# The ring of diagonal weight tiles for the PEER value products is lengthened and split over two SBUF regions

A Trainium2 kernel in raw Bass, reviewed for correctness before it was run.

## The reference

~~~python
import math
import jax, jax.numpy as jnp
from jax import lax
import numpy as np
D_MODEL = 1024
BATCH = 1
SEQ = 256
DEPTH = 1
HEAD_DIM = 64
D_MIX = D_MODEL
MOBA_HEADS = 8
MOBA_BLOCK = 256
MOBA_TOPK = 3
DIFF_HEADS = 4
DIFF_V_DIM = 2 * HEAD_DIM
Q_BLOCK = 128
MOBA_W = MOBA_HEADS * HEAD_DIM
DIFF_QK_W = DIFF_HEADS * 2 * HEAD_DIM
DIFF_V_W = DIFF_HEADS * DIFF_V_DIM
PROJ_COLS = 3 * MOBA_W + 2 * DIFF_QK_W + DIFF_V_W
SPLITS = (MOBA_W, 2 * MOBA_W, 3 * MOBA_W, 3 * MOBA_W + DIFF_QK_W, 3 * MOBA_W + 2 * DIFF_QK_W)
PEER_HEADS = 8
PEER_N_KEYS = 128
PEER_N_EXPERTS = PEER_N_KEYS * PEER_N_KEYS
PEER_D_QUERY = 256
PEER_D_HALF = PEER_D_QUERY // 2
PEER_TOPK = 16
PEER_CHUNK = 128
RMS_EPS = 1e-6
kernel_name = 'hybrid_moba_diffattn_peer_layer'
def rms_norm(x, g):
    xf = x.astype(jnp.float32)
    y = xf * lax.rsqrt(jnp.mean(xf * xf, axis=-1, keepdims=True) + RMS_EPS)
    return (y * g.astype(jnp.float32)).astype(x.dtype)
def alibi_slopes(n):
    return jnp.asarray(2.0 ** (-8.0 * np.arange(1, n + 1) / n), dtype=jnp.float32)
def lambda_init_fn(layer):
    return 0.8 - 0.6 * math.exp(-0.3 * layer)
def split_heads(t, n, dh):
    b, s, _ = t.shape
    return t.reshape(b, s, n, dh).transpose(0, 2, 1, 3)
def moba_query_block(q_blk, idx, k_blocks, v_blocks, q_start, slopes):
    n_h, n_q, d = q_blk.shape
    kk = idx.shape[-1]
    scale = d ** -0.5
    pos_q = q_start + jnp.arange(n_q, dtype=jnp.int32)
    own = q_start // MOBA_BLOCK
    blk_off = jnp.arange(MOBA_BLOCK, dtype=jnp.int32)
    h_ix = jnp.arange(n_h)[:, None, None]
    k_sel = k_blocks[h_ix, idx]
    v_sel = v_blocks[h_ix, idx]
    pos_sel = idx[..., None] * MOBA_BLOCK + blk_off
    s_sel = jnp.einsum('hqd,hqkjd->hqkj', q_blk, k_sel).astype(jnp.float32) * scale
    s_sel = s_sel - slopes[:, None, None, None] * (pos_q[None, :, None, None] - pos_sel).astype(jnp.float32)
    s_sel = jnp.where((idx < own)[..., None], s_sel, -jnp.inf)
    k_own = lax.dynamic_index_in_dim(k_blocks, own, axis=1, keepdims=False)
    v_own = lax.dynamic_index_in_dim(v_blocks, own, axis=1, keepdims=False)
    dist_own = pos_q[:, None] - (own * MOBA_BLOCK + blk_off)[None, :]
    s_own = jnp.einsum('hqd,hjd->hqj', q_blk, k_own).astype(jnp.float32) * scale
    s_own = s_own - slopes[:, None, None] * dist_own.astype(jnp.float32)
    s_own = jnp.where(dist_own >= 0, s_own, -jnp.inf)
    s = jnp.concatenate([s_sel.reshape(n_h, n_q, kk * MOBA_BLOCK), s_own], axis=-1)
    p = jax.nn.softmax(s, axis=-1).astype(v_own.dtype)
    p_sel = p[..., :kk * MOBA_BLOCK].reshape(n_h, n_q, kk, MOBA_BLOCK)
    p_own = p[..., kk * MOBA_BLOCK:]
    return jnp.einsum('hqkj,hqkjd->hqd', p_sel, v_sel) + jnp.einsum('hqj,hjd->hqd', p_own, v_own)
def moba_attention(q, k, v):
    b, n_h, s, d = q.shape
    nb = -(-s // MOBA_BLOCK)
    kk = min(MOBA_TOPK, nb)
    pad = nb * MOBA_BLOCK - s
    k_blocks = jnp.pad(k, ((0, 0), (0, 0), (0, pad), (0, 0))).reshape(b, n_h, nb, MOBA_BLOCK, d)
    v_blocks = jnp.pad(v, ((0, 0), (0, 0), (0, pad), (0, 0))).reshape(b, n_h, nb, MOBA_BLOCK, d)
    k_mean = jnp.mean(k_blocks.astype(jnp.float32), axis=3)
    gate = jnp.einsum('bhsd,bhnd->bhsn', q.astype(jnp.float32), k_mean)
    pos = jnp.arange(s, dtype=jnp.int32)
    past = jnp.arange(nb, dtype=jnp.int32)[None, :] < (pos // MOBA_BLOCK)[:, None]
    gate = jnp.where(past, gate, -jnp.inf)
    _, sel = lax.top_k(gate, kk)
    nqb = s // Q_BLOCK
    q_r = q.reshape(b, n_h, nqb, Q_BLOCK, d).transpose(0, 2, 1, 3, 4)
    sel_r = sel.reshape(b, n_h, nqb, Q_BLOCK, kk).transpose(0, 2, 1, 3, 4)
    starts = jnp.arange(nqb, dtype=jnp.int32) * Q_BLOCK
    slopes = alibi_slopes(n_h)
    def per_batch(args):
        q_b, sel_b, kb, vb = args
        return lax.map(lambda a: moba_query_block(a[0], a[1], kb, vb, a[2], slopes), (q_b, sel_b, starts))
    out = lax.map(per_batch, (q_r, sel_r, k_blocks, v_blocks))
    return out.transpose(0, 1, 3, 2, 4).reshape(b, s, n_h * d)
def diff_attention(q1, q2, k1, k2, v, lam):
    b, n_h, s, d = q1.shape
    scale = d ** -0.5
    slopes = alibi_slopes(n_h)[:, None, None]
    outs = []
    for i in range(s // Q_BLOCK):
        s0, e = i * Q_BLOCK, (i + 1) * Q_BLOCK
        dist = (jnp.arange(s0, e)[:, None] - jnp.arange(e)[None, :]).astype(jnp.float32)
        bias = jnp.where(dist >= 0, -slopes * dist, -jnp.inf)
        a1 = jax.nn.softmax(jnp.einsum('bhqd,bhkd->bhqk', q1[:, :, s0:e], k1[:, :, :e]).astype(jnp.float32) * scale + bias, axis=-1)
        a2 = jax.nn.softmax(jnp.einsum('bhqd,bhkd->bhqk', q2[:, :, s0:e], k2[:, :, :e]).astype(jnp.float32) * scale + bias, axis=-1)
        a = (a1 - lam * a2).astype(v.dtype)
        outs.append(jnp.einsum('bhqk,bhkd->bhqd', a, v[:, :, :e]))
    return jnp.concatenate(outs, axis=2)
def peer_ffn(x, w_query, sub_keys, u, v):
    b, s, dm = x.shape
    xt = x.reshape(b * s // PEER_CHUNK, PEER_CHUNK, dm)
    def chunk(xc):
        q = (xc @ w_query).reshape(PEER_CHUNK, PEER_HEADS, 2, PEER_D_HALF)
        sc = jnp.einsum('chpd,hpnd->chpn', q, sub_keys).astype(jnp.float32)
        s1, i1 = lax.top_k(sc[:, :, 0], PEER_TOPK)
        s2, i2 = lax.top_k(sc[:, :, 1], PEER_TOPK)
        cand = (s1[..., :, None] + s2[..., None, :]).reshape(PEER_CHUNK, PEER_HEADS, PEER_TOPK * PEER_TOPK)
        cand_idx = (i1[..., :, None] * PEER_N_KEYS + i2[..., None, :]).reshape(PEER_CHUNK, PEER_HEADS, PEER_TOPK * PEER_TOPK)
        best, pos = lax.top_k(cand, PEER_TOPK)
        experts = jnp.take_along_axis(cand_idx, pos, axis=-1)
        g = jax.nn.softmax(best, axis=-1)
        u_sel = u[experts]
        v_sel = v[experts]
        h = jax.nn.gelu(jnp.einsum('cd,chkd->chk', xc, u_sel), approximate=False)
        act = (h.astype(jnp.float32) * g).astype(v_sel.dtype)
        return jnp.einsum('chk,chkd->cd', act, v_sel)
    return lax.map(chunk, xt).reshape(b, s, dm)
def setup_inputs(seed: int = 0) -> dict:
    key = jax.random.key(seed)
    ks = jax.random.split(key, 13)
    f32 = jnp.float32
    def nrm(k, shape, scale):
        return jax.random.normal(k, shape, f32) * scale
    def gain(k, shape):
        return 1.0 + 0.02 * jax.random.normal(k, shape, f32)
    return {
        'x': nrm(ks[0], (BATCH, SEQ, D_MODEL), 1.0),
        'norm1_g': gain(ks[1], (DEPTH, D_MODEL)),
        'w_in': nrm(ks[2], (DEPTH, D_MODEL, PROJ_COLS), D_MODEL ** -0.5),
        'moba_qk_norm_g': gain(ks[3], (DEPTH, 2, HEAD_DIM)),
        'diff_qk_norm_g': gain(ks[4], (DEPTH, 2, HEAD_DIM)),
        'diff_lambda': nrm(ks[5], (DEPTH, 4, HEAD_DIM), 0.1),
        'diff_subln_g': gain(ks[6], (DEPTH, DIFF_V_DIM)),
        'w_out': nrm(ks[7], (DEPTH, D_MIX, D_MODEL), D_MIX ** -0.5),
        'norm2_g': gain(ks[8], (DEPTH, D_MODEL)),
        'peer_w_query': nrm(ks[9], (DEPTH, D_MODEL, PEER_HEADS * PEER_D_QUERY), D_MODEL ** -0.5),
        'peer_sub_keys': nrm(ks[10], (DEPTH, PEER_HEADS, 2, PEER_N_KEYS, PEER_D_HALF), PEER_D_HALF ** -0.5),
        'peer_u': nrm(ks[11], (DEPTH, PEER_N_EXPERTS, D_MODEL), D_MODEL ** -0.5),
        'peer_v': nrm(ks[12], (DEPTH, PEER_N_EXPERTS, D_MODEL), 0.3),
    }
def reference(x, norm1_g, w_in, moba_qk_norm_g, diff_qk_norm_g, diff_lambda, diff_subln_g, w_out, norm2_g, peer_w_query, peer_sub_keys, peer_u, peer_v):
    b, s, _ = x.shape
    for l in range(DEPTH):
        lam_init = lambda_init_fn(l)
        h = rms_norm(x, norm1_g[l])
        proj = h @ w_in[l]
        mq, mk, mv, dq, dk, dv = jnp.split(proj, SPLITS, axis=-1)
        mq = rms_norm(split_heads(mq, MOBA_HEADS, HEAD_DIM), moba_qk_norm_g[l, 0])
        mk = rms_norm(split_heads(mk, MOBA_HEADS, HEAD_DIM), moba_qk_norm_g[l, 1])
        moba_out = moba_attention(mq, mk, split_heads(mv, MOBA_HEADS, HEAD_DIM))
        dq = rms_norm(dq.reshape(b, s, DIFF_HEADS, 2, HEAD_DIM).transpose(0, 2, 3, 1, 4), diff_qk_norm_g[l, 0])
        dk = rms_norm(dk.reshape(b, s, DIFF_HEADS, 2, HEAD_DIM).transpose(0, 2, 3, 1, 4), diff_qk_norm_g[l, 1])
        lam_p = diff_lambda[l].astype(jnp.float32)
        lam = jnp.exp(jnp.dot(lam_p[0], lam_p[1])) - jnp.exp(jnp.dot(lam_p[2], lam_p[3])) + lam_init
        diff_o = diff_attention(dq[:, :, 0], dq[:, :, 1], dk[:, :, 0], dk[:, :, 1], split_heads(dv, DIFF_HEADS, DIFF_V_DIM), lam)
        diff_o = rms_norm(diff_o, diff_subln_g[l]) * (1.0 - lam_init)
        diff_out = diff_o.transpose(0, 2, 1, 3).reshape(b, s, DIFF_V_W)
        x = x + jnp.concatenate([moba_out, diff_out], axis=-1) @ w_out[l]
        x = x + peer_ffn(rms_norm(x, norm2_g[l]), peer_w_query[l], peer_sub_keys[l], peer_u[l], peer_v[l])
    return x
_drawn_inputs = setup_inputs
def setup_inputs(seed=0):
    import zlib
    import numpy as np
    out = dict(_drawn_inputs(seed))
    spreads = {}
    factors = {'moba_qk_norm_g': 5.768, 'diff_qk_norm_g': 3.136, 'diff_subln_g': 3.366, 'norm2_g': 3.195}
    for name, (base, spread) in spreads.items():
        noise = np.random.default_rng([zlib.crc32(name.encode()), seed]).standard_normal(out[name].shape)
        drawn = base * np.exp(spread * noise) if base else spread * noise
        out[name] = __import__('jax').numpy.asarray(drawn.astype(out[name].dtype))
    for name, factor in factors.items():
        out[name] = (out[name] * factor).astype(out[name].dtype)
    return out
~~~

## The kernel before

This version passed the check below.

Parts that the change does not touch are left out, as marked.

~~~python
import math
from contextlib import ExitStack
import concourse.bass as bass
from concourse import mybir
F32 = mybir.dt.float32
F32R = mybir.dt.float32r
U32 = mybir.dt.uint32
BF16 = mybir.dt.bfloat16
ALU = mybir.AluOpType
ACT = mybir.ActivationFunctionType
AX = mybir.AxisListType
P = 128
SEQ = 256
D = 1024
HALVES = SEQ // P
KD = D // P
HEAD = 64
MOBA_HEADS = 8
DIFF_HEADS = 4
COLS = 512
TOPK = 16
PEER_HEADS = 8
N_KEYS = 128
HP = PEER_HEADS * 2
EPS = 1e-6
LAM_INIT = 0.8 - 0.6 * math.exp(-0.3 * 0)
MASKED = -1.0e30
REMOVED = -3.0e38
W_LOADS = 4
W_PARTS = 3
CHUNK = 4 * COLS
PROJ_CHUNKS = 12
SBUF_END = 229344
CAND_ROWS = 17
BLOCK_ORDER = [3, 4, 0, 1, 5, 2]
QK_TURN = {0: 0, 1: 1, 2: 2, 3: 3}
QK_TENSOR = [2, 3, 0, 1]
INSTANCES = MOBA_HEADS + 2 * DIFF_HEADS
U_RING = 10
V_RING = 11
V_START = 13
WIDER = 104
WQ_ALONE = 4
DIAG_RING = 8
GROUP = 4
LAG = 8
ADDED_ROWS = (246, 248, 250, 252, 254)
UNITS = HALVES * PEER_HEADS
GATHERS = UNITS * TOPK
LATE = 10 * TOPK
LOOP_END = 15 * TOPK
GROUPS = GATHERS // GROUP
UNIT_GROUPS = TOPK // GROUP
EIGHT = TOPK // 2
PROBS = 9
PROBS_BANK = [2, 2, 3, 5, 5, 0, 1, 0, 1]
MIXES_READY = {0: 1, 3: 2, 4: 3}
MIX_AFTER = {0: 0, 4: 1, 6: 4}
D_VALUES = [1, 5]
M_VALUES = [3, 9]
M_EXPS = [4, 12]
SK_BANK = [5, 7, 7, 5]
G1, GQK, GSUB = 0, 8, 12
N_GAINS = 13
LATE_GAINS = N_GAINS - KD
def layer(nc, x, norm1_g, w_in, moba_g, diff_g, diff_lambda, subln_g, w_out, norm2_g, w_query, sub_keys,
          peer_u, peer_v, out):
    keep = ExitStack()
    base = (nc.sbuf_base + 31) // 32 * 32
    class Region:
        def __init__(self, at, end=None):
            self.at = at
            self.end = end
        def put(self, name, shape, dt=F32):
            t = nc.alloc_sbuf_tensor_at(name, shape, dt, offset=self.at)
            size = 2 if dt == BF16 else 4
            for n in shape[1:]:
                size *= n
            self.at += (size + 31) // 32 * 32
            assert self.end is None or self.at <= self.end
            return t
    whole = Region(base)
    ident = whole.put("ident", [P, P])
    gains = whole.put("gains", [P, N_GAINS])
    g2_row = whole.put("g2_row", [P, D])
    rows_at = whole.at
    g1_rows = whole.put("g1_rows", [KD, P])
    gain_rows = whole.put("gain_rows", [LATE_GAINS, P])
    lam_in = whole.put("lam_in", [P, 4 * HEAD])
    lam_prod = whole.put("lam_prod", [P, 2, HEAD])
    rows_end = whole.at
    tiny = {}
# ... lines 93 to 118 left out
    h_gelu = whole.put("h_gelu", [P, 4, TOPK])
    act_w = whole.put("act_w", [P, 4, TOPK])
    def block_of(size):
        at = whole.at
        whole.at += size
        assert whole.at <= SBUF_END
        return at
    K = 1024
    xn_at = block_of(16 * K)
# ... lines 128 to 130 left out
    qk_at = block_of(4 * K)
    sq_at = block_of(4 * K)
    skt_at = block_of(8 * K)
    scaled_at = block_of(8 * K)
    bias_at = block_of(8 * K)
    v_at = block_of(8 * K)
    x_at = block_of(8 * K)
    qt_at = block_of(8 * K)
    kt_at = block_of(8 * K)
    normed_at = block_of(4 * K)
    e_at = block_of(8 * K)
    mixed_at = block_of(2 * K)
    probs_at = block_of(4 * K)
    skn_at = block_of(8 * K)
    over = Region(xn_at)
    xn_hi = over.put("xn_hi", [P, KD, SEQ], F32R)
    xn_lo = over.put("xn_lo", [P, KD, SEQ], F32R)
    w_hi = Region(wh_at).put("w_hi", [P, W_PARTS, 4, COLS], F32R)
    w_lo = Region(wl_at).put("w_lo", [P, W_PARTS, 4, COLS], F32R)
    w_raw = Region(wr_at).put("w_raw", [P, W_LOADS, CHUNK])
    qk_raw = Region(qk_at).put("qk_raw", [P, HALVES, COLS])
    squares = Region(sq_at).put("squares", [P, 2, COLS])
    skT = Region(skt_at).put("skT", [P, HP, N_KEYS])
    scaled = Region(scaled_at).put("scaled", [P, HALVES, D])
    bias_t = Region(bias_at).put("bias_t", [P, MOBA_HEADS, SEQ])
    v_sb = Region(v_at).put("v_sb", [P, 2, HALVES, COLS])
    x_sb = Region(x_at).put("x_sb", [P, HALVES, D])
    over = Region(qt_at)
    qt = [over.put(f"qt{h}", [P, 2, 4, P]) for h in range(HALVES)]
    kt = Region(kt_at).put("kt", [P, 2, 4, SEQ])
    normed = Region(normed_at).put("normed", [P, 2, COLS])
    soft = Region(e_at).put("soft", [P, 4, COLS])
    mixed = Region(mixed_at).put("mixed", [P, COLS])
    probsT = Region(probs_at).put("probsT", [P, 2, COLS])
    sk_nat = Region(skn_at).put("sk_nat", [P, HP, P])
    mixT = [Region(skt_at + 4 * K).put("mixT0", [P, KD, P]), Region(xn_at).put("mixT1", [P, KD, P])]
    featT = [Region(normed_at).put("featT0", [P, KD, P]), Region(xn_at + 4 * K).put("featT1", [P, KD, P])]
    scores0 = Region(qk_at).put("scores0", [P, 4, 2, N_KEYS])
    scores1 = Region(bias_at).put("scores1", [P, PEER_HEADS, 2, N_KEYS])
    diag = Region(sq_at).put("diag", [P, DIAG_RING, P])
    wq_at = {0: wh_at, 1: wl_at, **{4 + i: wr_at + 8 * K * i for i in range(4)}}
    wq = {i: [(0, Region(at).put(f"wq{i}", [P, KD, 2 * P]))] for i, at in wq_at.items() if i <= WQ_ALONE}
    wq_rest = Region(wq_at[WQ_ALONE + 1], wr_at + 32 * K).put("wq_rest", [P, KD, (PEER_HEADS - 1 - WQ_ALONE) * 2 * P])
    wq[2] = [(0, Region(x_at, x_at + 4 * K).put("wq2_low", [P, KD // 2, 2 * P])),
             (KD // 2, Region(qt_at, qt_at + 4 * K).put("wq2_high", [P, KD // 2, 2 * P]))]
    wq[3] = [(0, Region(rows_at, rows_end).put("wq3_rows", [P, 2, 2 * P])),
             (2, Region(qk_sums_at, qk_sums_end).put("wq3_sums", [P, 1, 2 * P])),
             (3, whole.put("wq3_free", [P, KD - 3, 2 * P]))]
    assert whole.at <= SBUF_END
    def wq_block(i, k, c):
        if i > WQ_ALONE:
            at = (i - 1 - WQ_ALONE) * 2 * P + c * P
            return wq_rest[:, k, at:at + P]
        first, part = [piece for piece in wq[i] if piece[0] <= k][-1]
        return part[:, k - first, c * P:(c + 1) * P]
    u_at = [w + 8 * K + 4 * K * i for w in (wh_at, wl_at) for i in range(4)] + [xn_at + 8 * K, xn_at + 12 * K]
    u_rows = [Region(at).put(f"u_row{i}", [P, D]) for i, at in enumerate(u_at)]
    u_first = [Region(at).put(f"u_first{i}", [P, D]) for i, at in enumerate((sq_at, scaled_at + 4 * K))]
    def u_row(n):
        return u_first[n] if n < len(u_first) else u_rows[n % U_RING]
    v_row_at = [skn_at, skn_at + 4 * K, qt_at + 4 * K, kt_at, kt_at + 4 * K, e_at, e_at + 4 * K, probs_at, v_at, v_at + 4 * K,
                scaled_at, xn_at, xn_at + 4 * K]
    v_row_at += [at + 4 * K * i for at in wq_at.values() for i in range(2)] + [normed_at, qk_at]
    v_rows = [Region(at).put(f"v_row{i}", [P, D]) for i, at in enumerate(v_row_at)]
    v_place = [0, 1, V_RING, V_RING + 1] + list(range(2, V_RING))
    v_place += [(n - V_START) % V_RING for n in range(V_START, WIDER)]
    ring = [len(v_rows) - 2, len(v_rows) - 1] + v_place[WIDER - V_RING:WIDER]
    v_place += [ring[(n - WIDER) % len(ring)] for n in range(WIDER, LATE)]
    late_places = [V_RING + 2 + i for i in range(12)] + [v_place[LATE - len(ring) + i] for i in range(TOPK - 12)]
    v_place += [late_places[n % TOPK] for n in range(LATE, GATHERS)]
    v_turn = [v_place[:n + 1].count(at) for n, at in enumerate(v_place)]
    def v_row(n):
        return v_rows[v_place[n]]
    def v_before(n):
        return max((m for m in range(n) if v_place[m] == v_place[n]), default=-1)
    y_rows = [Region(x_at + 4 * K).put("y_rows0", [P, D]), Region(u_at[0]).put("y_rows1", [P, D])]
    added = Region(u_at[1]).put("added", [P, D])
    assert len(u_rows) == U_RING and len(v_place) == GATHERS and max(v_place) < len(v_rows)
    with keep:
        xg = keep.enter_context(nc.psum_tensor("xg", [P, 2, COLS], F32))
        xg_row = xg[:, :, :].rearrange("p c n -> p (c n)")
        in_xg = {6: xg[:, 0, :], 4: xg[:, 1, :]}
        ps = [in_xg[i] if i in in_xg else keep.enter_context(nc.psum_tensor(f"bank{i}", [P, COLS], F32)) for i in range(8)]
        def sem(name):
            return keep.enter_context(nc.semaphore(name))
        x_loaded = [sem(f"x_loaded{h}") for h in range(HALVES)]
        w_first_loaded = sem("w_first_loaded")
        g1_loaded = sem("g1_loaded")
        gains_loaded = sem("gains_loaded")
        lam_loaded = sem("lam_loaded")
        sk_loaded = sem("sk_loaded")
        w_loaded = [sem(f"w_loaded{i}") for i in range(W_LOADS)]
# ... lines 223 to 266 left out
        mixed_ready = sem("mixed_ready")
        probsT_done = sem("probsT_done")
        probsT_ready = sem("probsT_ready")
        values_done = sem("values_done")
# ... lines 271 to 302 left out
        def x2_bank(h, c):
            return 6 + h - 2 * c
        def y_bank(h, c):
            return x2_bank(h, c) if h else c
        def query_event(e):
            return divmod(e, HP)
        def multiplied(n):
            return n - sum(r < n for r in ADDED_ROWS)
        def v_here(eng, n):
            eng.wait_ge(v_landed[v_place[n]], 16 * v_turn[n])
# ... lines 313 to 315 left out
        def w_source(j):
            if j >= PROJ_CHUNKS:
                kh, c = divmod(j - PROJ_CHUNKS, 2)
                m, kh = w_out, 1 - kh
            else:
                w, kh = divmod(j, 2)
                m, c = w_in, BLOCK_ORDER[w]
            return m[0, kh * COLS:(kh + 1) * COLS, c * COLS:(c + 1) * COLS].rearrange("(k p) n -> p k n", p=P)
        def instance(n):
            if n < MOBA_HEADS:
                return 0, n // 2, HEAD * (n % 2)
            i, j = divmod(n - MOBA_HEADS, 2)
            return 1, i, HEAD * j
        def batch(b):
            h, at = (0, b) if b < 4 else (1, b - 4)
            wide = 4 // (h + 1)
            pair, r = divmod(at, 2)
            diff = pair < DIFF_HEADS // wide
            first = MOBA_HEADS + 2 * wide * pair + r if diff else 2 * (wide * pair - DIFF_HEADS) + r
            return h, wide, diff, first
        def batch_bank(b):
            return b % 2 + (2 if b < 4 else 0)
        def soft_cols(b):
            h, wide, _, _ = batch(b)
            return [slice(t * (h + 1) * P, (t + 1) * (h + 1) * P) for t in range(wide)]
        def normalise(eng, q):
            eng.tensor_tensor(normed[:, q % 2, :].rearrange("p (h d) -> p h d", d=HEAD),
# ... lines 343 to 345 left out
        def group_bank(w, h):
            return h + 2 if w == 0 else h
        block = keep.enter_context(nc.Block())
        @block.sync
# ... lines 350 to 399 left out
        def _(pool):
            pool.memset(ident[:, :], 0.0).then_inc(pool_step, 1)
            pool.wait_ge(pool_step, 1)
            pool.affine_select(out=ident[:, :], in_=ident[:, :], compare_op=ALU.not_equal, fill=1.0, base=0,
# ... lines 404 to 440 left out
            for g in range(GROUPS + LAG // GROUP):
# ... lines 442 to 454 left out
                if g * GROUP >= LAG:
                    for n in range(g * GROUP - LAG, (g + 1) * GROUP - LAG):
# ... lines 457 to 460 left out
                        if n == 7:
                            pool.wait_ge(probsT_done, PROBS)
                        if n == 9:
                            pool.wait_ge(values_done, PROBS)
# ... lines 465 to 468 left out
        def _(act):
            act.dma_start(g1_rows[:, :], norm1_g[0].rearrange("(r c) -> r c", c=P)).then_inc(g1_loaded, 16)
            act.wait_ge(ident_ready, 1)
            act.activation(tiny["unused"][:, :], ident[:, 0:2], ACT.Sqrt)
            def w_upper_first(part):
                act.wait_ge((w_first_loaded, w_loaded[0])[part], 16)
                act.activation(w_hi[:, 0, 2 * part:2 * part + 2, :].rearrange("p k n -> p (k n)"),
                               w_raw[:, 0, part * 2 * COLS:(part + 1) * 2 * COLS], ACT.Copy)\
                   .then_inc((w_hi_first, w_hi_done)[part], 1)
            def xn_upper(pair):
                act.wait_ge(xnT_done, pair + 1)
# ... lines 480 to 489 left out
            act.wait_ge(g1T_done, 1)
            act.activation(gains[:, G1:G1 + KD], ps[0][:, 0:KD], ACT.Copy).then_inc(g1_ready, 1)
            act.wait_ge(g1_ready, 1)
            w_upper_first(0)
# ... lines 494 to 498 left out
            def late_gains():
                act.wait_ge(gainsT_done, 1)
                act.activation(gains[:, KD:N_GAINS], ps[7][:, 0:LATE_GAINS], ACT.Copy).then_inc(gains_ready, 1)
                act.wait_ge(gains_ready, 1)
                act.activation(gains[:, GQK:GQK + 3:2], gains[:, GQK:GQK + 3:2], ACT.Copy, scale=HEAD ** -0.5)\
                   .then_inc(gains_ready, 1)
                act.activation(gains[:, GSUB:GSUB + 1], gains[:, GSUB:GSUB + 1], ACT.Copy, scale=1.0 - LAM_INIT)\
                   .then_inc(gains_ready, 1)
                act.wait_ge(gains_ready, 3)
            def group_copy(w, h):
# ... lines 509 to 515 left out
                else:
                    to = v_sb[:, 5 - w, h, :]
                act.activation(to, ps[group_bank(w, h)][:, :], ACT.Copy, scale=tiny["rstd"][:, h:h + 1]).then_inc(copied, 1)
            def qkT_evac(q):
                b, h = QK_TENSOR[q // 2], q % 2
                act.wait_ge(qkT_done, q + 1)
                to = qt[h][:, b // 2, :, :] if b % 2 == 0 else kt[:, b // 2, :, h * P:(h + 1) * P]
                act.activation(to, ps[4 + h][:, :].rearrange("p (b t) -> p b t", b=4), ACT.Copy,
                               scale=gains[:, GQK + b:GQK + b + 1]).then_inc(qkT_ready, 1)
            def skT_evac(j):
                act.wait_ge(skT_done, j + 1)
                act.activation(skT[:, 4 * j:4 * j + 4, :], ps[SK_BANK[j]][:, :].rearrange("p (a n) -> p a n", a=4), ACT.Copy)\
                   .then_inc(skT_ready, 1)
            def exponentials(b):
                h, wide, diff, first = batch(b)
                act.wait_ge(nmax_ready, b + 1)
                for t, cols in enumerate(soft_cols(b)):
                    c = h * INSTANCES + first + 2 * t
                    ins = act.activation(soft[:, b % 4, cols], soft[:, b % 4, cols], ACT.Exp, scale=-1.0,
                                         bias=tiny["nmax"][:, c:c + 1], accum_out=tiny["sums"][:, c:c + 1])
                ins.then_inc(exp_done, 1)
            def probs_evac(s):
                act.wait_ge(probsT_done, s + 1)
                need(act, values_done, s - 1)
                act.activation(probsT[:, s % 2, :], ps[PROBS_BANK[s]][:, :], ACT.Copy).then_inc(probsT_ready, 1)
            def d_squares(h):
                act.wait_ge(values_done, D_VALUES[h])
# ... lines 543 to 548 left out
            def mixT_evac(h, kh):
                act.wait_ge(mixT_done, 2 * h + 2 - kh)
                act.activation(mixT[h][:, 4 * kh:4 * kh + 4, :].rearrange("p k t -> p (k t)"), ps[5 + 2 * kh][:, :], ACT.Copy,
                               scale=gains[:, GSUB:GSUB + 1] if kh else 1.0).then_inc(mixT_ready, 1)
            for j in range(PROJ_CHUNKS):
                w = j // 2
# ... lines 555 to 616 left out
            def feat_evac(h, quad):
                act.wait_ge(featT_done, 2 * h + quad + 1)
                act.activation(featT[h][:, 4 * quad:4 * quad + 4, :].rearrange("p k t -> p (k t)"), ps[2 + quad][:, :],
                               ACT.Copy).then_inc(featT_ready[0], 1)
            def scores_evac(e):
                h, hp = query_event(e)
                act.wait_ge(scores_done, e + 1)
                act.wait_ge(rstd2_ready, h + 1)
                i, a = divmod(hp, 2)
                if h == 0:
                    need(act, expert_ready, i - 3)
                to = (scores0[:, i % 4, a, :], scores1[:, i, a, :])[h]
                act.activation(to, ps[2 + e % 2][:, 0:P], ACT.Copy, scale=tiny["rstd2"][:, h:h + 1]).then_inc(scores_ready, 1)
            def query_evac(e):
                act.wait_ge(query_done, e + 1)
                if e >= 2:
                    act.wait_ge(scores_done, e - 1)
                act.activation(qT[:, e % 2, :], ps[2 + e % 2][:, 0:P], ACT.Copy).then_inc(query_ready, 1)
            x2_squares(0, 0)
            feat_evac(0, 0)
# ... lines 637 to 641 left out
            query_evac(1)
            scores_evac(1)
            act.wait_ge(featT_done, 2)
            for c in range(2):
                act.activation(scaled[:, 0, c * COLS:(c + 1) * COLS], ps[x2_bank(0, c)][:, :], ACT.Copy).then_inc(x2_kept, 1)
            act.wait_ge(late_v_done, 1)
            act.activation(v_sb[:, 0, 1, :], ps[5][:, :], ACT.Copy, scale=tiny["rstd"][:, 1:2]).then_inc(copied, 1)
            skT_evac(1)
            exponentials(6)
            exponentials(7)
            query_evac(2)
            query_evac(3)
            scores_evac(2)
            scores_evac(3)
            probs_evac(3)
            skT_evac(2)
            skT_evac(3)
            probs_evac(4)
            exponentials(8)
            exponentials(9)
            probs_evac(5)
            probs_evac(6)
            def gate_exp(u):
                act.wait_ge(gexp_in, u + 1)
                act.activation(gexp[:, u, :], gexp[:, u, :], ACT.Exp).then_inc(gexp_done, 1)
            def gelu(g):
                u, s = divmod(g * GROUP, TOPK)
                act.wait_ge(u_used, (g + 1) * GROUP)
                act.activation(h_gelu[:, u % 4, s:s + GROUP], h_dot[:, u % 4, s:s + GROUP], ACT.Gelu).then_inc(gelu_done, 1)
            def diagonal(n):
                u, s = divmod(n, TOPK)
                m = multiplied(n)
                need(act, v_used, m - DIAG_RING + 1)
                act.activation(diag[:, m % DIAG_RING, :], ident[:, :], ACT.Copy, scale=act_w[:, u % 4, s:s + 1])\
                   .then_inc(diag_ready, 1)
            gate_exp(0)
            d_squares(1)
            exponentials(10)
            exponentials(11)
            probs_evac(7)
            probs_evac(8)
            d_deviation(1)
            for g in range(GROUPS + 1):
                if g < GROUPS:
                    gelu(g)
                if g == 11:
                    x2_deviation(1)
                if g:
                    act.wait_ge(act_ready, g)
                    for n in range((g - 1) * GROUP, g * GROUP):
                        if n not in ADDED_ROWS:
                            diagonal(n)
                        if n == 9:
                            mixT_evac(1, 1)
                            mixT_evac(1, 0)
                        if n == 25:
                            x2_squares(1, 0)
                            x2_squares(1, 1)
                        if n == 56:
                            feat_evac(1, 0)
                            feat_evac(1, 1)
                        u, at = divmod(n - 2, TOPK)
                        if u == 0:
                            if at == 4:
                                query_evac(4)
                            if at == 6:
                                query_evac(5)
                            if at == 7:
                                scores_evac(4)
                            if at == 9:
                                scores_evac(5)
                        if 0 <= u <= 4:
                            e = 2 * (u + 3)
                            if at == 10:
                                query_evac(e)
                            if at == 12:
                                query_evac(e + 1)
                            if at == 13:
                                scores_evac(e)
                            if at == 15:
                                scores_evac(e + 1)
                        u, at = divmod(n, TOPK)
                        if 5 <= u <= 8:
                            e = HP + 4 * (u - 5) + at // 4
                            if at % 4 == 1:
                                query_evac(e)
                            if at % 4 == 3:
                                scores_evac(e)
                        if n == GATHERS // 2 + DIAG_RING:
                            for c in range(2):
                                act.activation(y_rows[0][:, c * COLS:(c + 1) * COLS], ps[y_bank(0, c)][:, :], ACT.Copy)\
                                   .then_inc(y_ready[0], 1)
                if g % UNIT_GROUPS == 2 and 1 <= (g + 2) // UNIT_GROUPS < UNITS:
                    gate_exp((g + 2) // UNIT_GROUPS)
        @block.vector
        def _(dve):
            steps = [0]
            def mark(ins):
                steps[0] += 1
                ins.then_inc(dve_step, 1)
                return steps[0]
            def link(ins):
                dve.wait_ge(dve_step, mark(ins))
            def w_rest(j):
                dve.wait_ge(w_hi_done, j + 1)
                dve.tensor_tensor(w_lo[:, j % W_PARTS, :, :].rearrange("p k n -> p (k n)"), w_raw[:, j % W_LOADS, :],
                                  w_hi[:, j % W_PARTS, :, :].rearrange("p k n -> p (k n)").bitcast(F32), ALU.subtract)\
                   .then_inc(w_lo_done, 1)
            def w_rest_first(part):
                dve.wait_ge((w_hi_first, w_hi_done)[part], 1)
                dve.tensor_tensor(w_lo[:, 0, 2 * part:2 * part + 2, :].rearrange("p k n -> p (k n)"),
                                  w_raw[:, 0, part * 2 * COLS:(part + 1) * 2 * COLS],
                                  w_hi[:, 0, 2 * part:2 * part + 2, :].rearrange("p k n -> p (k n)").bitcast(F32), ALU.subtract)\
                   .then_inc((w_lo_first, w_lo_done)[part], 1)
            def xn_rest(pair):
                dve.wait_ge(xn_hi_done, pair + 1)
                for i in range(2):
                    k = 2 * pair + i
                    src, hi = ps[4 + pair][:, i * SEQ:(i + 1) * SEQ], xn_hi[:, k, :].bitcast(F32)
                    ins = dve.scalar_tensor_tensor(xn_lo[:, k, :], src, gains[:, G1 + k:G1 + k + 1], hi, ALU.mult, ALU.subtract)
                ins.then_inc(xn_lo_done, 1)
            w_rest_first(0)
# ... lines 764 to 768 left out
            def lam_dots():
                dve.wait_ge(lam_loaded, 16)
                for i in range(2):
                    dve.tensor_tensor_reduce(out=lam_prod[:, i, :], in0=lam_in[:, 2 * i * HEAD:(2 * i + 1) * HEAD],
                                             in1=lam_in[:, (2 * i + 1) * HEAD:(2 * i + 2) * HEAD], scale=1.0, scalar=0.0,
                                             op0=ALU.mult, op1=ALU.add, accum_out=tiny["dots"][:, i:i + 1])\
                       .then_inc(dots_ready, 1)
            def bias_and_max(b):
# ... lines 777 to 779 left out
                for t, cols in enumerate(soft_cols(b)):
                    c = h * INSTANCES + first + 2 * t
                    ins = dve.tensor_tensor_reduce(out=soft[:, b % 4, cols], in0=ps[batch_bank(b)][:, cols],
                                                   in1=bias_t[:, head + 2 * t, P - h * P:SEQ], scale=-1.0, scalar=-REMOVED,
                                                   op0=ALU.add, op1=ALU.min, accum_out=tiny["nmax"][:, c:c + 1])
                ins.then_inc(nmax_ready, 1)
            def mix_diff(b):
                h, wide, diff, first = batch(b)
                c = h * INSTANCES + first
                dve.wait_ge(exp_done, b + 2)
                need(dve, probsT_done, MIX_AFTER[b])
                link(dve.reciprocal(tiny["rsum"][:, c:c + 2 * wide], tiny["sums"][:, c:c + 2 * wide]))
                r = 4 * h + (first - MOBA_HEADS) // 2
# ... lines 793 to 899 left out
            def first_experts():
                first, read = slice(0, EIGHT), 0
                for a in range(2):
                    dve.wait_ge(scores_ready, a + 1)
                    link(dve.max(key_val[:, 0, a, first], scores0[:, 0, a, :]))
                    read = mark(dve.max_index(key_idx[:, 0, a, first], key_val[:, 0, a, first], scores0[:, 0, a, :]))
                dve.wait_ge(dve_step, read)
# ... lines 907 to 978 left out
            keys_at, positions_at = [0] * UNITS, [0] * UNITS
            def route(u, part):
                if part == 0:
                    keys_at[u] = top_keys(u, None if u else first_read)
# ... lines 983 to 1071 left out
            dve.wait_ge(v_used, multiplied(last))
            dve.tensor_tensor(added[:, right], ps[y_bank(1, 1)][:, :], added[:, right], ALU.add).then_inc(v_added, 1)
            dve.wait_ge(v_added, len(ADDED_ROWS) + 1)
            u, s = divmod(last, TOPK)
            v_here(dve, last)
            dve.scalar_tensor_tensor(y_rows[1][:, right], v_row(last)[:, right], act_w[:, u % 4, s:s + 1], added[:, right],
                                     ALU.mult, ALU.add).then_inc(y_ready[1], 1)
            dve.wait_ge(v_used, multiplied(GATHERS))
            dve.tensor_tensor(y_rows[1][:, left], ps[y_bank(1, 0)][:, :], added[:, left], ALU.add).then_inc(y_ready[1], 1)
        @block.tensor
        def _(pe):
            mm = pe.matmul
            pe.wait_ge(ident_ready, 1)
            pe.wait_ge(g1_loaded, 16)
            pe.transpose(ps[0][:, 0:KD], g1_rows[:, :], ident[0:KD, 0:KD]).then_inc(g1T_done, 1)
            for h in range(HALVES):
                pe.wait_ge(x_loaded[h], 16)
# ... lines 1089 to 1117 left out
            def mixed_transposes(s):
                pe.wait_ge(mixed_ready, MIXES_READY[s])
                for t in range(4):
                    ins = pe.transpose(ps[PROBS_BANK[s]][:, t * P:(t + 1) * P], mixed[:, t * P:(t + 1) * P], ident[:, :])
                ins.then_inc(probsT_done, 1)
            def soft_transposes(s, b):
                pe.wait_ge(exp_done, b + 1)
                for t in range(4):
                    ins = pe.transpose(ps[PROBS_BANK[s]][:, t * P:(t + 1) * P], soft[:, b % 4, t * P:(t + 1) * P], ident[:, :])
                ins.then_inc(probsT_done, 1)
            def values(s, b):
                h, wide, diff, first = batch(b)
# ... lines 1130 to 1139 left out
            for j in range(PROJ_CHUNKS):
# ... lines 1141 to 1159 left out
                if j == 1:
                    pe.wait_ge(gains_loaded, 16 * 5)
                    pe.transpose(ps[7][:, 0:LATE_GAINS], gain_rows[:, :], ident[0:LATE_GAINS, 0:LATE_GAINS]).then_inc(gainsT_done, 1)
                for h in range(HALVES if j >= 2 else 0):
                    if w == 5 and h == 1:
# ... lines 1165 to 1196 left out
            def x_into(c):
                mm(ps[x2_bank(1, c)][:, :], ident[:, :], x_sb[:, 1, c * COLS:(c + 1) * COLS], start=True, stop=False)
            def mix_transposes(h, kh):
                pe.wait_ge(mix_ready, 2 * h + 2 - kh)
                for k in range(4 * kh, 4 * kh + 4):
                    ins = pe.transpose(ps[5 + 2 * kh][:, (k % 4) * P:(k % 4 + 1) * P], scaled[:, h, k * P:(k + 1) * P], ident[:, :])
                ins.then_inc(mixT_done, 1)
            def out_product(h, c, kh, k):
# ... lines 1205 to 1210 left out
                if h == 0 and kh == 0 and k == 0:
                    pe.wait_ge(x_added, c + 1)
                ins = mm(ps[x2_bank(h, c)][:, :], mixT[h][:, 4 * kh + k, :], w_raw[:, j % W_LOADS, k * COLS:(k + 1) * COLS],
                         start=h == 0 and kh == 1 and k == 0, stop=last or (h == 0 and k == 3), skip_group_check=h == 0)
                if last:
# ... lines 1216 to 1235 left out
            def x2_transposes(h, quad):
                pe.wait_ge(x2_scaled, 2 * h + quad + 1)
                for k in range(4 * quad, 4 * quad + 4):
                    ins = pe.transpose(ps[2 + quad][:, (k % 4) * P:(k % 4 + 1) * P], scaled[:, h, k * P:(k + 1) * P],
                                       ident[:, :])
                ins.then_inc(featT_done, 1)
            def key_scores(e):
                h, hp = query_event(e)
                pe.wait_ge(query_ready, e + 1)
                mm(ps[2 + e % 2][:, 0:P], qT[:, e % 2, :], skT[:, hp, :], start=True, stop=True).then_inc(scores_done, 1)
            def query(e):
                h, hp = query_event(e)
                i, c = divmod(hp, 2)
                if c == 0 and i <= WQ_ALONE:
                    pe.wait_ge(wq_loaded[i], 16 * len(wq[i]))
# ... lines 1251 to 1254 left out
                for k in range(KD):
                    if e == 0 and k % 4 == 0:
                        pe.wait_ge(featT_ready[k // 4], 1)
                    if e == 1 and k == 5:
                        key_scores(0)
                    ins = mm(ps[2 + e % 2][:, 0:P], wq_block(i, k, c), featT[h][:, k, :],
                             start=k == 0, stop=k == KD - 1)
                ins.then_inc(query_done, 1)
# ... lines 1263 to 1301 left out
            pe.wait_ge(probsT_ready, 6)
            logits(10)
            pe.wait_ge(probsT_ready, 7)
            logits(11)
            values(5, 8)
            values(6, 9)
            pe.wait_ge(nmax_ready, 11)
            soft_transposes(7, 10)
            pe.wait_ge(nmax_ready, 12)
            soft_transposes(8, 11)
            values(7, 10)
            values(8, 11)
            pe.wait_ge(x2_kept, 2)
            pe.wait_ge(probsT_ready, PROBS)
            for c in range(2):
                mm(ps[y_bank(0, c)][:, :], ident[:, :], scaled[:, 0, c * COLS:(c + 1) * COLS], start=True, stop=True)\
                    .then_inc(x2_moved, 1)
            def out_step(step):
                if step == 0:
                    x_into(0)
                elif step < 5:
                    out_product(1, 0, 1, step - 1)
                elif step == 5:
                    pe.wait_ge(mixT_ready, 4)
                    x_into(1)
                elif step < 10:
                    out_product(1, 1, 1, step - 6)
                else:
                    out_product(1, (step - 10) // 4, 0, (step - 10) % 4)
            def row_product(n):
                m = multiplied(n)
                h = n // (GATHERS // 2)
                for c in range(2 if n < GATHERS - 1 else 1):
                    ins = mm(ps[y_bank(h, c)][:, :], diag[:, m % DIAG_RING, :],
                             v_row(n)[:, c * COLS:(c + 1) * COLS],
                             start=False, stop=True, skip_group_check=True)
                ins.then_inc(v_used, 1)
            for n in range(LATE):
                u, at = divmod(n, TOPK)
                pe.wait_ge(diag_ready, n + 1)
                v_here(pe, n)
                row_product(n)
                if n == 8:
                    mix_transposes(1, 1)
                    mix_transposes(1, 0)
                if n == 11:
                    pe.wait_ge(mixT_ready, 3)
                if 11 <= n <= 15:
                    out_step(n - 11)
                if 16 <= n <= 22:
                    for step in range(2 * n - 27, min(2 * n - 25, 18)):
                        out_step(step)
                if n == 52:
                    pe.wait_ge(scores_ready, 12)
                    x2_transposes(1, 0)
                    x2_transposes(1, 1)
                if n == 57:
                    pe.wait_ge(featT_ready[0], 3)
                if n == 4:
                    query(4)
                if n == 6:
                    query(5)
                if n == 7:
                    key_scores(4)
                if n == 9:
                    key_scores(5)
                if u <= 4:
# ... lines 1369 to 1383 left out
            with pe.Fori(0, LOOP_END - LATE, TOPK) as done:
                for n in range(LATE, LATE + TOPK):
                    pe.wait_ge(diag_ready, done + (n + 1))
                    pe.wait_ge(v_landed[v_place[n]], done + 16 * v_turn[n])
                    row_product(n)
            for n in range(LOOP_END, GATHERS):
                if n not in ADDED_ROWS:
                    pe.wait_ge(diag_ready, multiplied(n) + 1)
                    v_here(pe, n)
                    row_product(n)
_INS = ['x', 'norm1_g', 'w_in', 'moba_qk_norm_g', 'diff_qk_norm_g', 'diff_lambda', 'diff_subln_g', 'w_out', 'norm2_g',
        'peer_w_query', 'peer_sub_keys', 'peer_u', 'peer_v']
def kernel(**inputs):
# ... lines 1397 to 1402 left out
    for name in _INS:
        a = _np.ascontiguousarray(inputs[name])
        arrays[f"in_{name}_dram"] = a
        args.append(nc.dram_tensor(f"in_{name}_dram", a.shape, _mybir.dt.from_np(a.dtype), kind="ExternalInput").ap())
    args.append(nc.dram_tensor("out_0_dram", (1, SEQ, D), _mybir.dt.float32, kind="ExternalOutput").ap())
    layer(nc, *args)
    r = _run(nc, [arrays], core_ids=[0])
    return r.results[0]["out_0_dram"]
~~~

## The change

ScalarE builds one diagonal matrix per expert row outside `ADDED_ROWS`, and TensorE multiplies it with the gathered V row. The change lengthens the ring of diagonals from 8 to 12, so that ScalarE can run further ahead of TensorE while V rows are still landing. The first eight tiles stay in the old `squares` space. Four more go into the space of `mixed`, which is free once the differential probabilities have been transposed, and `diag_place` maps a product number to its tile.

~~~diff
--- before.py
+++ after.py
@@ -40,9 +40,10 @@
 V_RING = 11
 V_START = 13
 WIDER = 104
 WQ_ALONE = 4
-DIAG_RING = 8
+DIAG_RING = 12
+DIAG_FIRST = 8
 GROUP = 4
 LAG = 8
 ADDED_ROWS = (246, 248, 250, 252, 254)
 UNITS = HALVES * PEER_HEADS
@@ -55,8 +56,9 @@
 PROBS = 9
 PROBS_BANK = [2, 2, 3, 5, 5, 0, 1, 0, 1]
 MIXES_READY = {0: 1, 3: 2, 4: 3}
 MIX_AFTER = {0: 0, 4: 1, 6: 4}
+MIXES_LAST = max(MIXES_READY)
 D_VALUES = [1, 5]
 M_VALUES = [3, 9]
 M_EXPS = [4, 12]
 SK_BANK = [5, 7, 7, 5]
@@ -166,9 +168,10 @@
     mixT = [Region(skt_at + 4 * K).put("mixT0", [P, KD, P]), Region(xn_at).put("mixT1", [P, KD, P])]
     featT = [Region(normed_at).put("featT0", [P, KD, P]), Region(xn_at + 4 * K).put("featT1", [P, KD, P])]
     scores0 = Region(qk_at).put("scores0", [P, 4, 2, N_KEYS])
     scores1 = Region(bias_at).put("scores1", [P, PEER_HEADS, 2, N_KEYS])
-    diag = Region(sq_at).put("diag", [P, DIAG_RING, P])
+    diag_parts = [Region(sq_at, sq_at + 4 * K).put("diag_first", [P, DIAG_FIRST, P]),
+                  Region(mixed_at, mixed_at + 2 * K).put("diag_rest", [P, DIAG_RING - DIAG_FIRST, P])]
     wq_at = {0: wh_at, 1: wl_at, **{4 + i: wr_at + 8 * K * i for i in range(4)}}
     wq = {i: [(0, Region(at).put(f"wq{i}", [P, KD, 2 * P]))] for i, at in wq_at.items() if i <= WQ_ALONE}
     wq_rest = Region(wq_at[WQ_ALONE + 1], wr_at + 32 * K).put("wq_rest", [P, KD, (PEER_HEADS - 1 - WQ_ALONE) * 2 * P])
     wq[2] = [(0, Region(x_at, x_at + 4 * K).put("wq2_low", [P, KD // 2, 2 * P])),
@@ -185,8 +188,11 @@
         return part[:, k - first, c * P:(c + 1) * P]
     u_at = [w + 8 * K + 4 * K * i for w in (wh_at, wl_at) for i in range(4)] + [xn_at + 8 * K, xn_at + 12 * K]
     u_rows = [Region(at).put(f"u_row{i}", [P, D]) for i, at in enumerate(u_at)]
     u_first = [Region(at).put(f"u_first{i}", [P, D]) for i, at in enumerate((sq_at, scaled_at + 4 * K))]
+    def diag_place(m):
+        part, at = divmod(m % DIAG_RING, DIAG_FIRST)
+        return diag_parts[part][:, at, :]
     def u_row(n):
         return u_first[n] if n < len(u_first) else u_rows[n % U_RING]
     v_row_at = [skn_at, skn_at + 4 * K, qt_at + 4 * K, kt_at, kt_at + 4 * K, e_at, e_at + 4 * K, probs_at, v_at, v_at + 4 * K,
                 scaled_at, xn_at, xn_at + 4 * K]
@@ -671,16 +677,17 @@
             def diagonal(n):
                 u, s = divmod(n, TOPK)
                 m = multiplied(n)
                 need(act, v_used, m - DIAG_RING + 1)
-                act.activation(diag[:, m % DIAG_RING, :], ident[:, :], ACT.Copy, scale=act_w[:, u % 4, s:s + 1])\
+                act.activation(diag_place(m), ident[:, :], ACT.Copy, scale=act_w[:, u % 4, s:s + 1])\
                    .then_inc(diag_ready, 1)
             gate_exp(0)
             d_squares(1)
             exponentials(10)
             exponentials(11)
             probs_evac(7)
             probs_evac(8)
+            act.wait_ge(probsT_done, MIXES_LAST + 1)
             d_deviation(1)
             for g in range(GROUPS + 1):
                 if g < GROUPS:
                     gelu(g)
@@ -726,9 +733,9 @@
                             if at % 4 == 1:
                                 query_evac(e)
                             if at % 4 == 3:
                                 scores_evac(e)
-                        if n == GATHERS // 2 + DIAG_RING:
+                        if n == GATHERS // 2 + DIAG_FIRST:
                             for c in range(2):
                                 act.activation(y_rows[0][:, c * COLS:(c + 1) * COLS], ps[y_bank(0, c)][:, :], ACT.Copy)\
                                    .then_inc(y_ready[0], 1)
                 if g % UNIT_GROUPS == 2 and 1 <= (g + 2) // UNIT_GROUPS < UNITS:
@@ -1331,9 +1338,9 @@
             def row_product(n):
                 m = multiplied(n)
                 h = n // (GATHERS // 2)
                 for c in range(2 if n < GATHERS - 1 else 1):
-                    ins = mm(ps[y_bank(h, c)][:, :], diag[:, m % DIAG_RING, :],
+                    ins = mm(ps[y_bank(h, c)][:, :], diag_place(m),
                              v_row(n)[:, c * COLS:(c + 1) * COLS],
                              start=False, stop=True, skip_group_check=True)
                 ins.then_inc(v_used, 1)
             for n in range(LATE):
~~~

## The check

The check is the build for the chip, then a run in the instruction-level simulator with its race detector on. The run must end, and the outputs must be finite and agree with the reference within bounds. The ways it can end:

A. it passes
B. a data race: two accesses to the same memory (SBUF, PSUM or DRAM) that nothing orders, a PSUM bank conflict among them
C. a semaphore race: a wait that different increments can meet, or an increment or clear that is not ordered with a wait and can change what the wait sees
D. deadlock or hang: instructions wait on each other for ever, whether the build finds the cycle, the simulator stops, or the run times out
E. NaN or inf turns up in an output or on the way
F. wrong values: finite, but they differ from the reference by more than the check allows
G. a read of memory that was never written or still holds another tile's data, or an access out of bounds
H. the build refuses the kernel: no space, an operand or instruction that the hardware rules do not allow, or a check of the builder such as low-precision accumulation
I. the chip stops the program with an error

## The review, before the run

**Space and mapping: safe.** `diag_first` takes 8 × 512 B = 4 KiB at `sq_at`, and `diag_rest` takes 4 × 512 B = 2 KiB at `mixed_at`. Both fit their bounded regions. `divmod(m % DIAG_RING, DIAG_FIRST)` gives part 0 with 0..7, or part 1 with 0..3.

**Reuse of `mixed`: safe.** The last reader is `mixed_transposes(4)`, which increments `probsT_done` to 5. ScalarE waits for `MIXES_LAST + 1` = 5, and `probs_evac(8)` has already waited for 9. No `v_row_at` or `u_at` entry shown lies on `mixed_at`.

**Unrolled rows 0..159: safe for the ring.** ScalarE writes `diag_place(m)` after `need(act, v_used, m - DIAG_RING + 1)`, so row m-12 has been used. TensorE waits for `diag_ready >= n + 1` and reads the same tile. The tail from 240 uses `multiplied(n)` on both sides, so it agrees too.

**Evacuation of `y_rows[0]`: weaker than before, probably still ordered.** It stays at n = 136. The diagonal there now waits only for `v_used >= 125`, where the old ring gave 129. Rows 125 to 127 still add into banks 0 and 1, so this wait alone no longer covers the first half.

Other waits probably close the gap. At n = 129 ScalarE runs `query_evac(28)`, and at n = 135 `scores_evac(29)`. These need matmuls that TensorE most likely issues after row 127, though that part of the listing is left out. The Trainium skill's page "TensorE: Matmul & The Clock Gate" says matmuls finish in program order, so such a wait would cover the earlier rows.

**The runtime loop on TensorE: least trust.** `with pe.Fori(0, LOOP_END - LATE, TOPK) as done` runs 80 / 16 = 5 trips over a body emitted once for n = 160..175. The semaphore waits carry `done`, and the V places repeat every 16 rows. `row_product(n)`, however, fixes `diag_place(n)` when the body is emitted, so every trip reads tiles (160 + i) % 12.

ScalarE's loop is unrolled in Python and writes the true row number modulo 12. With a ring of 8 the step of 16 was a multiple of the ring and the two agreed. Now 16 % 12 = 4, and they drift:

- `done` = 0: they agree.
- `done` = 16: TensorE at row n reads the tile of row n-4.
- `done` = 32: it reads the tile of row n-8.
- `done` = 48: they agree again, because 48 is a multiple of 12.
- `done` = 64: it is off by 4 again.

Take row 176, the first of the second trip. ScalarE put it in tile 8, but TensorE reads tile 4. Tile 4 holds row 172, and next row 184. ScalarE may write row 184 once `v_used >= 184 - 12 + 1` = 173, which says only that row 172 is finished. TensorE's read at row 176 waits only for `diag_ready >= 177`. Nothing orders that read with the write of row 184.

The longer chains do not help. `act_ready` follows the U dots. The Pool queue's waits on V places go back about 16 rows, so they give less than 173.

The overlap is real in time. V gathers trail U gathers by `LAG` = 8 rows, so ScalarE can be well ahead while TensorE waits in `v_landed`. In the third trip the overwriting row is n+4, which is closer still.

Even without the race, 48 rows of the second token half would be multiplied by another row's weights. The output would be finite and wrong. The race is met during the simulation, before the outputs are compared.

**Counts and hang: safe.** `diag_ready` and `v_used` still rise once per product, and the thresholds in the loop match their totals. A longer ring only relaxes ScalarE's wait.

**Numerics, dtypes, unwritten reads: safe.** Every tile the loop reads was written many rows earlier, with fp32 values and 128 × 128 shape.

Chances: A 2, B 77, C 1, D 1, E 1, F 17, G 1, H 0, I 0.

Forecast: B.

## The result

The version failed with a data race.

~~~text
RaceCondition: Single-core race (core 0)
WRITE(diag_first_126) without proper synchronization with prior op READ(diag_first_126) which is PE instruction #1168, but this WRITE is only synchronized with PE instructions through #1160.
Prior Instruction I-6924 :  PE Matmult out=[dt.float32@bank5_set:[[512, 128], [1, 512]]] in=[dt.float32@v_row13_162_set+512:[[1024, 128], [1, 512]], dt.float32@diag_first_126_set+512:[[1024, 128], [1, 128]]] start_tensor_calc=False stop_tensor_calc=True tile_size=(128, 128) tile_position=(0, 0)  update:S[v_used]++1
Current Instruction I-3292 : ACT Activation wait:S[v_used]>=173 out=[dt.float32@diag_first_126_set+512:[[1024, 128], [1, 128]]] in=[dt.float32@ident_49_set:[[128, 128], [1, 128]], 0, dt.float32@act_w_99_set+56:[[64, 128], [1, 1]], 0] func=ActivationFunctionType.Copy  update:S[diag_ready]++1
~~~

## The repair

A later version passed the same check. Against the failing version:

~~~diff
--- before.py
+++ after.py
@@ -35,20 +35,20 @@
 BLOCK_ORDER = [3, 4, 0, 1, 5, 2]
 QK_TURN = {0: 0, 1: 1, 2: 2, 3: 3}
 QK_TENSOR = [2, 3, 0, 1]
 INSTANCES = MOBA_HEADS + 2 * DIFF_HEADS
 U_RING = 10
 V_RING = 11
 V_START = 13
 WIDER = 104
 WQ_ALONE = 4
-DIAG_RING = 12
 DIAG_FIRST = 8
+DIAG_EARLY = 12
 GROUP = 4
 LAG = 8
 ADDED_ROWS = (246, 248, 250, 252, 254)
 UNITS = HALVES * PEER_HEADS
 GATHERS = UNITS * TOPK
 LATE = 10 * TOPK
 LOOP_END = 15 * TOPK
 GROUPS = GATHERS // GROUP
 UNIT_GROUPS = TOPK // GROUP
@@ -163,58 +163,65 @@
     normed = Region(normed_at).put("normed", [P, 2, COLS])
     soft = Region(e_at).put("soft", [P, 4, COLS])
     mixed = Region(mixed_at).put("mixed", [P, COLS])
     probsT = Region(probs_at).put("probsT", [P, 2, COLS])
     sk_nat = Region(skn_at).put("sk_nat", [P, HP, P])
     mixT = [Region(skt_at + 4 * K).put("mixT0", [P, KD, P]), Region(xn_at).put("mixT1", [P, KD, P])]
     featT = [Region(normed_at).put("featT0", [P, KD, P]), Region(xn_at + 4 * K).put("featT1", [P, KD, P])]
     scores0 = Region(qk_at).put("scores0", [P, 4, 2, N_KEYS])
     scores1 = Region(bias_at).put("scores1", [P, PEER_HEADS, 2, N_KEYS])
-    diag_parts = [Region(sq_at, sq_at + 4 * K).put("diag_first", [P, DIAG_FIRST, P]),
-                  Region(mixed_at, mixed_at + 2 * K).put("diag_rest", [P, DIAG_RING - DIAG_FIRST, P])]
+    diag_sq = Region(sq_at, sq_at + 4 * K).put("diag_sq", [P, DIAG_FIRST, P])
+    diag_mixed = Region(mixed_at, mixed_at + 2 * K).put("diag_mixed", [P, DIAG_EARLY - DIAG_FIRST, P])
     wq_at = {0: wh_at, 1: wl_at, **{4 + i: wr_at + 8 * K * i for i in range(4)}}
     wq = {i: [(0, Region(at).put(f"wq{i}", [P, KD, 2 * P]))] for i, at in wq_at.items() if i <= WQ_ALONE}
     wq_rest = Region(wq_at[WQ_ALONE + 1], wr_at + 32 * K).put("wq_rest", [P, KD, (PEER_HEADS - 1 - WQ_ALONE) * 2 * P])
     wq[2] = [(0, Region(x_at, x_at + 4 * K).put("wq2_low", [P, KD // 2, 2 * P])),
              (KD // 2, Region(qt_at, qt_at + 4 * K).put("wq2_high", [P, KD // 2, 2 * P]))]
     wq[3] = [(0, Region(rows_at, rows_end).put("wq3_rows", [P, 2, 2 * P])),
              (2, Region(qk_sums_at, qk_sums_end).put("wq3_sums", [P, 1, 2 * P])),
              (3, whole.put("wq3_free", [P, KD - 3, 2 * P]))]
     assert whole.at <= SBUF_END
     def wq_block(i, k, c):
         if i > WQ_ALONE:
             at = (i - 1 - WQ_ALONE) * 2 * P + c * P
             return wq_rest[:, k, at:at + P]
         first, part = [piece for piece in wq[i] if piece[0] <= k][-1]
         return part[:, k - first, c * P:(c + 1) * P]
     u_at = [w + 8 * K + 4 * K * i for w in (wh_at, wl_at) for i in range(4)] + [xn_at + 8 * K, xn_at + 12 * K]
     u_rows = [Region(at).put(f"u_row{i}", [P, D]) for i, at in enumerate(u_at)]
     u_first = [Region(at).put(f"u_first{i}", [P, D]) for i, at in enumerate((sq_at, scaled_at + 4 * K))]
-    def diag_place(m):
-        part, at = divmod(m % DIAG_RING, DIAG_FIRST)
-        return diag_parts[part][:, at, :]
     def u_row(n):
         return u_first[n] if n < len(u_first) else u_rows[n % U_RING]
     v_row_at = [skn_at, skn_at + 4 * K, qt_at + 4 * K, kt_at, kt_at + 4 * K, e_at, e_at + 4 * K, probs_at, v_at, v_at + 4 * K,
                 scaled_at, xn_at, xn_at + 4 * K]
     v_row_at += [at + 4 * K * i for at in wq_at.values() for i in range(2)] + [normed_at, qk_at]
     v_rows = [Region(at).put(f"v_row{i}", [P, D]) for i, at in enumerate(v_row_at)]
     v_place = [0, 1, V_RING, V_RING + 1] + list(range(2, V_RING))
     v_place += [(n - V_START) % V_RING for n in range(V_START, WIDER)]
     ring = [len(v_rows) - 2, len(v_rows) - 1] + v_place[WIDER - V_RING:WIDER]
     v_place += [ring[(n - WIDER) % len(ring)] for n in range(WIDER, LATE)]
     late_places = [V_RING + 2 + i for i in range(12)] + [v_place[LATE - len(ring) + i] for i in range(TOPK - 12)]
     v_place += [late_places[n % TOPK] for n in range(LATE, GATHERS)]
     v_turn = [v_place[:n + 1].count(at) for n, at in enumerate(v_place)]
     def v_row(n):
         return v_rows[v_place[n]]
     def v_before(n):
         return max((m for m in range(n) if v_place[m] == v_place[n]), default=-1)
+    freed = LATE - len(ring) + TOPK - 12
+    diag_freed = Region(v_row_at[v_place[freed]]).put("diag_freed", [P, TOPK - DIAG_FIRST, P])
+    diag_all = [diag_sq[:, i, :] for i in range(DIAG_FIRST)]
+    diag_all += [diag_mixed[:, i, :] for i in range(DIAG_EARLY - DIAG_FIRST)]
+    diag_all += [diag_freed[:, i, :] for i in range(TOPK - DIAG_FIRST)]
+    diag_turn = [m % DIAG_EARLY for m in range(LATE)]
+    diag_turn += [m % TOPK if m % TOPK < DIAG_FIRST else m % TOPK + DIAG_EARLY - DIAG_FIRST for m in range(LATE, GATHERS)]
+    def diag_before(m):
+        first = freed if diag_turn[m] >= DIAG_EARLY else -1
+        return max((i for i in range(m) if diag_turn[i] == diag_turn[m]), default=first)
     y_rows = [Region(x_at + 4 * K).put("y_rows0", [P, D]), Region(u_at[0]).put("y_rows1", [P, D])]
     added = Region(u_at[1]).put("added", [P, D])
     assert len(u_rows) == U_RING and len(v_place) == GATHERS and max(v_place) < len(v_rows)
     with keep:
         xg = keep.enter_context(nc.psum_tensor("xg", [P, 2, COLS], F32))
         xg_row = xg[:, :, :].rearrange("p c n -> p (c n)")
         in_xg = {6: xg[:, 0, :], 4: xg[:, 1, :]}
         ps = [in_xg[i] if i in in_xg else keep.enter_context(nc.psum_tensor(f"bank{i}", [P, COLS], F32)) for i in range(8)]
         def sem(name):
@@ -671,20 +678,20 @@
                 act.wait_ge(gexp_in, u + 1)
                 act.activation(gexp[:, u, :], gexp[:, u, :], ACT.Exp).then_inc(gexp_done, 1)
             def gelu(g):
                 u, s = divmod(g * GROUP, TOPK)
                 act.wait_ge(u_used, (g + 1) * GROUP)
                 act.activation(h_gelu[:, u % 4, s:s + GROUP], h_dot[:, u % 4, s:s + GROUP], ACT.Gelu).then_inc(gelu_done, 1)
             def diagonal(n):
                 u, s = divmod(n, TOPK)
                 m = multiplied(n)
-                need(act, v_used, m - DIAG_RING + 1)
-                act.activation(diag_place(m), ident[:, :], ACT.Copy, scale=act_w[:, u % 4, s:s + 1])\
+                need(act, v_used, diag_before(m) + 1)
+                act.activation(diag_all[diag_turn[m]], ident[:, :], ACT.Copy, scale=act_w[:, u % 4, s:s + 1])\
                    .then_inc(diag_ready, 1)
             gate_exp(0)
             d_squares(1)
             exponentials(10)
             exponentials(11)
             probs_evac(7)
             probs_evac(8)
             act.wait_ge(probsT_done, MIXES_LAST + 1)
             d_deviation(1)
@@ -1333,19 +1340,19 @@
                     x_into(1)
                 elif step < 10:
                     out_product(1, 1, 1, step - 6)
                 else:
                     out_product(1, (step - 10) // 4, 0, (step - 10) % 4)
             def row_product(n):
                 m = multiplied(n)
                 h = n // (GATHERS // 2)
                 for c in range(2 if n < GATHERS - 1 else 1):
-                    ins = mm(ps[y_bank(h, c)][:, :], diag_place(m),
+                    ins = mm(ps[y_bank(h, c)][:, :], diag_all[diag_turn[m]],
                              v_row(n)[:, c * COLS:(c + 1) * COLS],
                              start=False, stop=True, skip_group_check=True)
                 ins.then_inc(v_used, 1)
             for n in range(LATE):
                 u, at = divmod(n, TOPK)
                 pe.wait_ge(diag_ready, n + 1)
                 v_here(pe, n)
                 row_product(n)
                 if n == 8:
~~~

## Why

**The cause.** TensorE runs rows 160 to 239 in a runtime loop, `with pe.Fori(0, LOOP_END - LATE, TOPK) as done:`. It has 80 / 16 = 5 trips over a body emitted once for n = 160..175. The semaphore waits in that body carry `done`. `row_product(n)` does not, so its operand `diag_place(m)` is fixed when the body is emitted: tile (160 + i) % 12 on every trip. ScalarE's loop is unrolled and writes tile m % 12 for the true row. With `DIAG_RING = 8` the step of 16 was a multiple of the ring and both sides agreed. With 12, 16 % 12 = 4. The sides differ by 4, 8 and 4 rows in the second, third and fifth trips, and agree in the first and fourth.

**How the message comes about.**
- The write has `act_w_99_set+56`. The row of `act_w` is 4 × 16, so 56 means u % 4 = 3 and s = 8, which fits row 184 (u = 11). Its wait is 184 - 12 + 1 = 173, as printed. Its tile is 184 % 12 = 4, hence offset 4 × 128 = 512.
- The read uses `v_row13`, column half 1, and `bank5`, which is `y_bank(1, 1)`. Place 13 is `late_places[0]`, so n % 16 = 0. The body's first row is n = 160, and 160 % 12 = 4, the same tile.
- `v_used` reaches 173 at row 172's second matmul. Two matmuls per row put row 176's second matmul 8 further on, and 1168 - 1160 = 8. The read is therefore row 176, the first row of the second trip. ScalarE put that row's own diagonal in tile 176 % 12 = 8.

The wait on 173 covers row 172, the row whose diagonal tile 4 held. It says nothing about row 176, which reads tile 4 by mistake.

**The repair.** `diag_turn` keeps period 12 only for m below `LATE`, where TensorE's code is unrolled. From `LATE` on it has period `TOPK` = 16: tiles 0..7 of `diag_sq`, then entries 12..19, which are `diag_freed`. The body's `diag_all[diag_turn[m]]` is now the right tile on every trip, because the loop step equals the period. This cures the fault: it corrects both the order and the tile that is read.

`need(act, v_used, diag_before(m) + 1)` is needed as well, because the distance between reuses changes at `LATE`. Row 160 takes tile 0, last used by row 156, and so waits for 157.

The eight extra tiles lie in the V place of row `freed` = 160 - 13 + 4 = 151. That place is 9, which `late_places` does not contain. Their first writes wait for `v_used` >= 152, after row 151 has been multiplied.

The new names `diag_sq` and `diag_mixed` have no part in the cure. `MIXES_LAST` and the `y_rows[0]` evacuation at `GATHERS // 2 + DIAG_FIRST` are the same in the failing and the passing version, so neither caused the failure.

**Not settled.** The failing run stopped at the race, so the wrong values were never compared. The message does not explain its instruction numbering; the count of 8 fits two matmuls per row.

## On a chip

Yes, by the code: in the second, third and fifth trips (48 rows) TensorE takes its diagonal from a tile that ScalarE fills for other rows, so the second token half would be wrong whatever the timing. The overwrite itself is also a real hazard, since the skill page "Trainium Architecture — The Big Picture" says engines run in parallel and unsynchronised access to the same memory is unsafe. Neither was run on a chip.

## The review in hindsight

The review was right, and the step that decided it was setting the loop step against the ring: "Now 16 % 12 = 4, and they drift". It then worked out one tile, and the tool reported the same case: row 184's write into tile 4 after 173, against row 176's read. It also placed the race ahead of the wrong values, which separated B from F.

"Every tile the loop reads was written many rows earlier" holds for the memory, because all 12 tiles have been written many times by row 160, and that is what rules out an unwritten read. It does not say that the content belongs to the row that reads it.

The claim that "The longer chains do not help" rested on Pool and VectorE lines that are left out; the tool's report bears it out for this pair. The doubt over `y_rows[0]` was rightly left as "probably still ordered": the repair keeps that line and the early ring of 12, and it passed.

## What to carry to other kernels

When a ring's length changes, look for every runtime loop whose body is emitted once and indexes the ring with a Python number. Check that the loop step, counted in products, is a multiple of the period with which the other side walks the slots, or that the operand's address carries the loop variable; waits that carry it are not enough. Compare both sides' slot for the second trip, not only the first. If the length changes part-way through, compute each reuse wait from the slot's real previous user, as `diag_before` does.
